# A change to a kernel

A Trainium2 kernel in raw Bass. Each change is traced through the code before it is run; then its result is given, and at the end why.

## The inputs

From the reference program:

~~~python
D_MODEL = 1024
BATCH = 1
SEQ = 256
DEPTH = 2
GRID_W = 64
CTX_LEN = 256
LN_EPS = 1e-5
D_CONV = 512
CONV_WIDTH = 31
N_Q_HEADS = 8
N_KV_HEADS = 2
HEAD_DIM = 64
WINDOW = 128
BLOCK = 128
ROPE_BASE = 10000.0
D_ATTN = N_Q_HEADS * HEAD_DIM
D_KV = N_KV_HEADS * HEAD_DIM
N_MLSTM_HEADS = 4
MLSTM_HEAD_DIM = 128
D_MLSTM = N_MLSTM_HEADS * MLSTM_HEAD_DIM
CHUNK = 64
N_GATE_COLS = 2 * 2 * N_MLSTM_HEADS
N_BRANCHES = 3
IN_SPLITS = (2 * D_CONV, D_ATTN, D_KV, D_KV, D_MLSTM, D_MLSTM, D_MLSTM, D_MLSTM, N_GATE_COLS, N_BRANCHES * D_MODEL)
D_IN = 2 * D_CONV + D_ATTN + 2 * D_KV + 4 * D_MLSTM + N_GATE_COLS + N_BRANCHES * D_MODEL
N_EXPERTS = 16
N_GROUPS = 4
EXPERTS_PER_GROUP = N_EXPERTS // N_GROUPS
TOP_K = 2
D_EXPERT = 512
kernel_name = "hybrid_conv_swa_mlstm_moe_dit"
_drawn_inputs = setup_inputs
def setup_inputs(seed: int = 0) -> dict:
    key = jax.random.key(seed)
    ks = iter(jax.random.split(key, 40))
    f32 = jnp.float32
    def nrm(shape, scale):
        return jax.random.normal(next(ks), shape, f32) * scale
    D = D_MODEL
    beta = (8.0 * DEPTH) ** -0.25
    f_bias = jnp.linspace(3.0, 6.0, N_MLSTM_HEADS, dtype=f32)
    ig_b = nrm((DEPTH, 2, N_MLSTM_HEADS), 0.1)
    fg_b = f_bias + nrm((DEPTH, 2, N_MLSTM_HEADS), 0.1)
    return {
        "x": nrm((BATCH, SEQ, D), 1.0),
        "c": nrm((BATCH, D), 1.0),
        "ctx": nrm((BATCH, CTX_LEN, D), 1.0),
        "c_ctx": nrm((D,), 1.0),
        "ln_in_g": 1.0 + nrm((D,), 0.02),
        "ln_in_b": nrm((D,), 0.02),
        "w_router": nrm((D, N_EXPERTS), D ** -0.5),
        "b_router": nrm((N_EXPERTS,), 0.01),
        "w_mod": nrm((DEPTH, D, 6 * D), D ** -0.5),
        "b_mod": nrm((DEPTH, 6 * D), 0.02),
        "w_in": nrm((DEPTH, D, D_IN), D ** -0.5),
        "conv_w": nrm((DEPTH, CONV_WIDTH, D_CONV), CONV_WIDTH ** -0.5),
        "conv_b": nrm((DEPTH, D_CONV), 0.02),
        "conv_ln_g": 1.0 + nrm((DEPTH, D_CONV), 0.02),
        "conv_ln_b": nrm((DEPTH, D_CONV), 0.02),
        "w_a_out": nrm((DEPTH, D_CONV, D), D_CONV ** -0.5),
        "attn_sink": nrm((DEPTH, N_Q_HEADS), 0.5),
        "w_b_out": nrm((DEPTH, D_ATTN, D), D_ATTN ** -0.5),
        "mlstm_gate_b": jnp.stack([ig_b, fg_b], axis=2),
        "mlstm_norm_g": 1.0 + nrm((DEPTH, D_MLSTM), 0.02),
        "w_c_out": nrm((DEPTH, D_MLSTM, D), D_MLSTM ** -0.5),
        "w_out": nrm((DEPTH, D, D), beta * D ** -0.5),
        "ln1_g": 1.0 + nrm((DEPTH, D), 0.02),
        "ln1_b": nrm((DEPTH, D), 0.02),
        "moe_w_gu": nrm((DEPTH, N_EXPERTS, D, 2 * D_EXPERT), D ** -0.5),
        "moe_w_dn": nrm((DEPTH, N_EXPERTS, D_EXPERT, D), beta * D_EXPERT ** -0.5),
        "ln2_g": 1.0 + nrm((DEPTH, D), 0.02),
        "ln2_b": nrm((DEPTH, D), 0.02),
    }
def setup_inputs(seed=0):
    import zlib
    import numpy as np
    out = dict(_drawn_inputs(seed))
    spreads = {}
    factors = {'conv_b': 6.042,
     'conv_ln_g': 7.382,
     'conv_ln_b': 8.0,
     'attn_sink': 22.82,
     'mlstm_norm_g': 7.351}
    for name, (base, spread) in spreads.items():
        noise = np.random.default_rng([zlib.crc32(name.encode()), seed]).standard_normal(out[name].shape)
        drawn = base * np.exp(spread * noise) if base else spread * noise
        out[name] = __import__('jax').numpy.asarray(drawn.astype(out[name].dtype))
    for name, factor in factors.items():
        out[name] = (out[name] * factor).astype(out[name].dtype)
    return out
~~~

## The kernel

This version passes the check below. Parts that the changes do not touch are left out, as marked.

~~~python
from contextlib import ExitStack
import numpy as np
import concourse.bass as bass
from concourse import mybir
F32 = mybir.dt.float32
ALU = mybir.AluOpType
ACT = mybir.ActivationFunctionType
AX_X = mybir.AxisListType.X
P = 128
D = 1024
KD = D // P
DEPTH = 2
S_LAT, S_CTX = 256, 256
T = S_LAT + S_CTX
TT = T // P
D_CONV, TAPS = 512, 31
PAD = TAPS // 2
CT = D_CONV // P
NQ, NKV, DH = 8, 2, 64
NH, MH = 4, 128
WINDOW, GRID_W, ROPE_BASE = 128, 64, 10000.0
NE, NG, EPG, DE, TOP_K = 16, 4, 4, 512, 2
# ... lines 23 to 28 left out
NS = 6
# ... lines 30 to 34 left out
SH1, SC1, G1, SH2, SC2, G2 = 0, 8, 16, 24, 32, 40
N_MOD = 6 * KD
UNITS = [(h, d) for h in range(NH) for d in range(2)]
def token_tiles(layer):
    return TT if layer < DEPTH - 1 else S_LAT // P
def attention_units(layer):
# ... lines 41 to 46 stand in the diff
        full = [(P, 2 * P)] if d == 0 else []
    elif s == 1:
# ... lines 49 to 63 left out
    return out
def blocks(layer):
# ... lines 66 to 75 stand in the diff
        order += [("v", l), ("ig", l)]
        order += [("qk", l, t) for t in (4, 5, 0, 1, 2, 3)]
# ... lines 78 to 99 stand in the diff
        order += [("g2", l, c) for c in range(4)]
        order += [("count", l)]
# ... lines 102 to 111 left out
    partner = np.arange(P) + np.where(second, -nf, nf)
    perm = np.zeros((P, P), np.float32)
    perm[partner, np.arange(P)] = 1.0
# ... lines 115 to 128 left out
def build(nc, a, out):
    order, place = psum_order()
    with ExitStack() as ctx:
        def sb(name, shape):
            return ctx.enter_context(nc.sbuf_tensor(name, shape, F32))
# ... lines 134 to 136 left out
        arena = sb("arena", [P, KD, T])
        upad = sb("upad", [P, CT, 2, S_LAT + 2 * PAD])
        convT = sb("convT", [P, CT, T])
        qkT = sb("qkT", [P, 6, T])
        v_tok = sb("v_tok", [P, TT, NKV * DH])
# ... lines 142 to 144 left out
        yab = sb("yab", [P, 8, T])
        wgate = sb("wgate", [P, KD, P])
        wrouter = sb("wrouter", [P, KD, NE])
        ident = sb("ident", [P, P])
        perm = sb("perm", [P, P])
        before = sb("before", [P, P])
        block_row = sb("block_row", [1, 32])
        rope = sb("rope", [P, 2, S_LAT])
# ... lines 153 to 160 stand in the diff
        modT = sb("modT", [P, DEPTH, N_MOD, 2])
        gate_bias = sb("gate_bias", [P, DEPTH])
# ... lines 163 to 166 left out
        gate_cols = sb("gate_cols", [P, 8, 64])
# ... lines 168 to 171 left out
        mv = sb("mv", [P, TT, 2])
        sd = sb("sd", [P, TT])
# ... lines 174 to 179 stand in the diff
        r_sel = sb("r_sel", [P, TT, NE])
# ... lines 181 to 197 left out
        n_blocks = [blocks(l) for l in range(DEPTH)]
# ... lines 199 to 204 stand in the diff
        s_buf = arena
        w_buf = arena
# ... lines 207 to 225 left out
        def sem(name):
            return ctx.enter_context(nc.semaphore(name))
        ready = [sem(f"psum_ready{b}") for b in range(BANKS)]
        drained = [sem(f"psum_drained{b}") for b in range(BANKS)]
        loaded = [sem(f"slot_loaded{s}") for s in range(NS)]
        k_copy_loaded = sem("k_copy_loaded")
        setup_loaded = sem("setup_loaded")
        x_loaded = sem("x_loaded")
        ln_loaded = sem("ln_rows_loaded")
        wgate_loaded = sem("wgate_loaded")
# ... lines 236 to 247 stand in the diff
        hc_ready, hsq_ready, hvar, hstd, hn_ready = (sem("head_centered"), sem("head_squares"), sem("head_var"),
                                                     sem("head_std"), sem("head_normed"))
        merged_ready = sem("merged_ready")
        ROLE = {"x0": 0, "x1": 1, "g": 2, "h": 3, "u": 4, "d0": 5, "d1": 6}
        blk_ready = {r: sem(f"block_{r}_ready") for r in ROLE}
        blk_drained = {r: sem(f"block_{r}_drained") for r in ROLE}
# ... lines 254 to 259 left out
        dve_chain, act_chain, out_sent = sem("dve_chain"), sem("act_chain"), sem("out_sent")
        def bank(*key):
            return psum[place[key][0]]
        def wait_ready(eng, *key):
            eng.wait_ge(ready[place[key][0]], place[key][1] + 1)
        def wait_bank(pe, *key):
            if place[key][1] > 0:
                pe.wait_ge(drained[place[key][0]], place[key][1])
        def wait_drained(eng, *key):
            eng.wait_ge(drained[place[key][0]], place[key][1] + 1)
        def ready_of(*key):
            return ready[place[key][0]]
        def drained_of(*key):
            return drained[place[key][0]]
# ... lines 274 to 284 left out
        def slot8(s):
            return ring[:, s, :].rearrange("p (k n) -> p k n", k=KD)
        def slot4(s):
            return ring[:, s, :].rearrange("p (k n) -> p k n", k=FT)
        stream = []
        for l in range(DEPTH):
# ... lines 291 to 299 stand in the diff
            used(("kk", l), ("qk", l, 5))
            for c in range(2):
                used(("q", l, c), ("qk", l, 2 * c + 1))
            for c in range(4):
                used(("mqk", l, c), ("mqk", l, 2 * c + 1))
            for c in range(2):
# ... lines 306 to 311 stand in the diff
                used(("bgb", l, j), ("bgb", l, last))
                used(("bgc", l, j), ("bgc", l, last))
# ... lines 314 to 325 left out
        index = {key: n for n, (key, _, _) in enumerate(stream)}
        def slot_of(*key):
            return index[key] % NS
        def wait_slot(eng, *key):
            eng.wait_ge(loaded[index[key] % NS], 32 * (index[key] // NS + 1))
        block = ctx.enter_context(nc.Block())
        @block.sync
        def _(sp):
            def load(key, offset=None):
                s = index[key] % NS
# ... lines 336 to 342 stand in the diff
                    j = key[2]
                    pairs = [(w8[:, :, g * P:(g + 1) * P],
                              win[l][:, :, C_A + g * D_CONV + j * P:C_A + g * D_CONV + (j + 1) * P]) for g in range(2)]
                elif kind == "v":
                    pairs = [(w8[:, 4 * g:4 * g + 4, 0:P], win[l][:, 4 * g:4 * g + 4, C_V:C_V + P]) for g in range(2)]
                elif kind == "kk":
                    copies = [(w8[:, :, (2 * g + r) * DH:(2 * g + r + 1) * DH],
                               win[l][:, :, C_K + g * DH:C_K + (g + 1) * DH]) for r in range(2) for g in range(NKV)]
                    pairs = copies[0:2]
                    for dst, src in copies[2:4]:
                        sp.dma_start(dst, src).then_inc(k_copy_loaded, 16)
                elif kind in ("q", "mqk", "mv", "mo"):
                    c0 = {"q": C_Q, "mqk": C_MQ, "mv": C_MV, "mo": C_MO}[kind] + 256 * key[2]
                    pairs = [(w8[:, 4 * g:4 * g + 4, :], win[l][:, 4 * g:4 * g + 4, c0:c0 + 256]) for g in range(2)]
                elif kind in ("bga", "bgb", "bgc"):
                    c0 = C_BG + "abc".index(kind[2]) * D + 256 * key[2]
                    pairs = [(w8[:, 4 * g:4 * g + 4, :], win[l][:, 4 * g:4 * g + 4, c0:c0 + 256]) for g in range(2)]
                elif kind == "yab":
                    c = slice(256 * key[2], 256 * key[2] + 256)
                    pairs = [(w8[:, 4 * g:4 * g + 4, :], wbr[l][g][:, :, c]) for g in range(2)]
                elif kind == "yc":
                    c = slice(256 * key[2], 256 * key[2] + 256)
                    pairs = [(w8[:, 2 * g:2 * g + 2, :], wbr[l][2][:, 2 * g:2 * g + 2, c]) for g in range(2)]
                elif kind == "out":
                    c = slice(256 * key[2], 256 * key[2] + 256)
                    pairs = [(w8[:, 4 * g:4 * g + 4, :], wout[l][:, 4 * g:4 * g + 4, c]) for g in range(2)]
                else:
                    e, x = offset, key[3]
                    half = int(x[1])
                    if x[0] == "d":
                        src = a["moe_w_dn"][l, e].rearrange("(k p) n -> p k n", p=P)[:, :, half * 512:half * 512 + 512]
                    else:
                        c = "gu".index(x[0]) * DE
                        src = a["moe_w_gu"][l, e].rearrange("(k p) n -> p k n", p=P)[:, 4 * half:4 * half + 4, c:c + DE]
                    pairs = [(w4[:, 2 * g:2 * g + 2, :], src[:, 2 * g:2 * g + 2, :]) for g in range(2)]
                for dst, src in pairs:
                    sp.dma_start(dst, src).then_inc(loaded[s], 16)
            def load_when_free(key, offset=None):
                n = index[key]
                if n >= NS:
                    sp.wait_ge(stream[n - NS][1], stream[n - NS][2])
                load(key, offset)
            def load_tokens(l, b, u):
                sp.dma_start(x_blk[:, u, :], xs[bass.ds(b * CAP, CAP), :]).then_inc(x_blk_loaded[u], 16)
            def expert(b):
                return sp.value_load(expert_id[0:1, bass.ds(b, 1)], min_val=0, max_val=NE - 1)
            keys = [key for key, _, _ in stream]
            at = 0
# ... lines 391 to 405 stand in the diff
                    e = expert(0)
                    for x in ("g0", "g1", "u0", "u1"):
                        load_when_free(("moe", l, 0, x), e)
                    sp.wait_ge(scattered, 16 * sum(2 * token_tiles(x) for x in range(l + 1)))
# ... lines 410 to 469 left out
        def _(pool):
# ... lines 471 to 510 left out
            for l in range(DEPTH):
# ... lines 512 to 515 left out
                for typ in range(2):
                    for d in range(2):
                        c = C_MG + 8 * d + 4 * typ
# ... lines 519 to 525 stand in the diff
                    for u, (b0, b1) in enumerate(((0, nb // 2), (nb // 2, nb))):
                        pool.dma_start(rows[:, b0:b1, :], zeros.unsqueeze(1).broadcast_to([P, b1 - b0, D]))\
                            .then_inc(y_stored[u], 16)
                for which, (g, b) in enumerate((("ln1_g", "ln1_b"), ("ln2_g", "ln2_b"))):
                    if which == 0:
                        wait_ready(pool, "bgc", l, KD - 1)
# ... lines 532 to 544 left out
        n_att = [0, len(attention_units(0)), len(attention_units(0)) + len(attention_units(1))]
        @block.tensor
        def _(pe):
            def mm(dst, lhsT, rhs, start=True, stop=True):
                return nc.tensor.matmul(dst, lhsT, rhs, start=start, stop=stop)
            def done(ins, *key):
                ins.then_inc(ready_of(*key), 1)
            pe.wait_ge(setup_loaded, SETUP)
            prep = bank("prep")
            n_small = N_MOD + 12
# ... lines 555 to 561 stand in the diff
                    last = nc.tensor.transpose(prep[:, o:o + TAPS], cw_rows[:, l, j * P:(j + 1) * P],
                                               ident[0:TAPS, 0:TAPS])
            done(last, "prep")
# ... lines 565 to 589 stand in the diff
                        wait_bank(pe, which and "tr2" or "tr1", l, k)
# ... lines 591 to 599 left out
                def by_channel(w, cols, width, *key):
                    wait_bank(pe, *key)
                    for k in range(KD):
                        last = mm(bank(*key)[:, 0:width], w[:, k, cols:cols + P], uT[:, k, 0:width], k == 0, k == KD - 1)
                    done(last, *key)
# ... lines 605 to 627 left out
                for t in range(6):
                    wait_drained(pe, "qk", l, t)
                    wait_bank(pe, "perm", l, t)
                    done(mm(bank("perm", l, t)[:, 0:S_LAT], perm[:, :], qkT[:, t, 0:S_LAT]), "perm", l, t)
                for c in range(4):
# ... lines 633 to 639 stand in the diff
                        for h in range(tiles // 2):
                            wait_bank(pe, kind, l, c, h)
                            for t in (2 * h, 2 * h + 1):
                                for k in range(KD):
# ... lines 644 to 665 stand in the diff
                    if i < len(units):
                        qt, h = units[i]
                        k0, k1 = key_range(qt)
# ... lines 669 to 681 left out
                    if 0 <= i - 3 < len(units):
                        m = i - 3
                        qt, h = units[m]
                        k0, k1 = key_range(qt)
                        if m == 0:
                            wait_drained(pe, "v", l)
# ... lines 688 to 698 stand in the diff
                    for h in range(TT // 2):
                        wait_drained(pe, "mv", l, c, h)
                for i in range(len(UNITS) + 2):
# ... lines 702 to 713 left out
                    if 0 <= i - 2 < len(UNITS):
# ... lines 715 to 717 left out
                        for half in range(nt // 2):
                            wait_bank(pe, "hv", l, m, half)
                            for t in (2 * half, 2 * half + 1):
                                tiles = scan_tiles(t, d)
                                for s in tiles:
                                    o = (t % 2) * (MH + 1)
                                    last = mm(bank("hv", l, m, half)[:, o:o + MH + 1],
# ... lines 725 to 730 stand in the diff
                    for t in range(nt):
# ... lines 732 to 744 stand in the diff
                    wab, wc = slot8(slot_of("yab", l, j // 2)), slot8(slot_of("yc", l, j // 2))
                    for key, w, k0, y, y0 in (("ya", wab, 0, yab, 0), ("yb", wab, 4, yab, 4), ("yc_", wc, 0, yc, 0)):
# ... lines 747 to 750 left out
                        for k in range(4):
                            last = mm(bank(key, l, j)[:, 0:n], w[:, k0 + k, cols:cols + P], y[:, y0 + k, 0:n],
# ... lines 753 to 758 stand in the diff
                        for j in range(4):
                            last = mm(bank(*key)[:, j * P:(j + 1) * P],
                                      modT[:, l, first + 4 * (c % 2) + j, c // 2:c // 2 + 1].broadcast_to([P, P]),
                                      ident[:, :])
# ... lines 763 to 772 stand in the diff
                                last = mm(bank("out", l, c, h)[:, (t % 2) * 256:(t % 2 + 1) * 256],
# ... lines 774 to 866 left out
        def _(act):
            chain = [0]
            def link(ins):
                chain[0] += 1
                ins.then_inc(act_chain, 1)
                act.wait_ge(act_chain, chain[0])
# ... lines 873 to 875 left out
            def norm_std(first, tiles):
                act.wait_ge(ln_var, first)
                f(sd[:, 0:tiles], mv[:, 0:tiles, 1], ACT.Sqrt, bias=eps[:, :]).then_inc(ln_std, 1)
            act.wait_ge(consts_set, 1)
            norm_std(1, TT)
# ... lines 881 to 887 stand in the diff
                        wait_ready(act, key, l, k)
# ... lines 889 to 894 left out
                for j in range(CT):
# ... lines 896 to 898 left out
                    f(arena[:, 4 + j % 2, 0:n], bank("gate", l, j)[:, 0:n], ACT.Sigmoid).then_inc(drained_of("gate", l, j), 1)
                wait_ready(act, "v", l)
                f(v_tok[:, :, :], bank("v", l)[:, :].rearrange("p (t d) -> p t d", t=TT), ACT.Copy)\
                    .then_inc(drained_of("v", l), 1)
                for t in (4, 5, 0, 1, 2, 3):
# ... lines 904 to 909 stand in the diff
                    f(mqk[:, t, 0:w], bank("mqk", l, t)[:, 0:w], ACT.Copy,
                      scale=1.0 if t < 4 else K_SCALE).then_inc(drained_of("mqk", l, t), 1)
                for c in range(2):
                    for h in range(TT // 2):
                        wait_ready(act, "mv", l, c, h)
                        key = ("mv", l, c, h)
# ... lines 916 to 921 stand in the diff
                        wait_ready(act, *key)
                        f(mo_tok[:, 2 * h:2 * h + 2, 2 * c:2 * c + 2, :],
                          bank(*key)[:, :].rearrange("p (t g d) -> p t g d", t=2, g=2), ACT.Sigmoid)\
# ... lines 925 to 932 stand in the diff
                for j in range(CT):
                    f(yab[:, j, 0:n], convT[:, j, 0:n], ACT.Silu, bias=smallT[:, l, N_MOD + 8 + j:N_MOD + 9 + j],
                      scale=smallT[:, l, N_MOD + 4 + j:N_MOD + 5 + j]).then_inc(ya_ready, 1)
# ... lines 936 to 941 left out
                for i in range(len(units) + 2):
# ... lines 943 to 950 left out
                    if 0 <= i - 2 < len(units):
                        m = i - 2
                        k0, k1 = key_range(units[m][0])
                        wait_ready(act, "PT", l, m)
                        if m >= 2:
# ... lines 956 to 961 stand in the diff
                    act.wait_ge(tri_ready, len(UNITS) * l + i + 1)
# ... lines 963 to 1027 left out
        def _(dve):
            v = nc.vector
            chain = [0]
            def link(ins):
                chain[0] += 1
                ins.then_inc(dve_chain, 1)
                dve.wait_ge(dve_chain, chain[0])
# ... lines 1035 to 1042 left out
            wait_ready(dve, "prep")
            prep = bank("prep")
            v.tensor_copy(smallT[:, :, :], prep[:, 0:120].rearrange("p (l c) -> p l c", l=DEPTH))
            v.tensor_copy(cT[:, :, :], prep[:, 120:136].rearrange("p (c k) -> p k c", c=2)).then_inc(c_ready, 1)
# ... lines 1047 to 1052 stand in the diff
                    link(v.bn_stats(st[:, t, 6:12], H[:, t, 512:1024]))
                    last = v.bn_aggr(mv[:, t, :], st[:, t, :])
# ... lines 1055 to 1058 left out
                for t in range(tiles):
                    link(v.tensor_scalar(H[:, t, :], H[:, t, :], mv[:, t, 0:1], rstd[:, t:t + 1], ALU.subtract, ALU.mult))
                    link(v.tensor_tensor(H[:, t, :], H[:, t, :], ln_g, ALU.mult))
                    v.tensor_tensor(H[:, t, :], H[:, t, :], ln_b, ALU.add).then_inc(h_ready, 1)
            dve.wait_ge(x_loaded, 32)
            layer_norm(0, TT)
            for l in range(DEPTH):
# ... lines 1066 to 1078 stand in the diff
                        wait_ready(dve, key, l, k)
                        for c in range(max(1, tiles // 2)):
# ... lines 1081 to 1099 left out
                for w in range(TAPS):
                    for j in range(CT):
                        src = upad[:, j, 0:streams, w:w + S_LAT]
# ... lines 1103 to 1108 left out
                    if w < TAPS - 1:
# ... lines 1110 to 1122 stand in the diff
                    .then_inc(drained_of("mean", l), 1)
                wait_drained(dve, "var", l)
                link(v.reciprocal(yab[:, 0, 0:n], yab[:, 0, 0:n]))
                v.tensor_tensor(convT[:, :, 0:n], convT[:, :, 0:n],
                                yab[:, 0:1, 0:n].broadcast_to([P, CT, n]), ALU.mult).then_inc(scaled_ready, 1)
# ... lines 1128 to 1150 left out
                link(v.tensor_tensor(grow[0:64, 3, :], grow[0:64, 3, :], grow[0:64, 0, :], ALU.add))
                link(v.tensor_scalar(grow[0:64, 0, :], grow[0:64, 0, :], -1.0, None, ALU.mult))
# ... lines 1153 to 1162 stand in the diff
                        qt, h = units[i]
                        k0, k1 = key_range(qt)
# ... lines 1165 to 1168 left out
                        if k0 == 0:
                            ins = v.scalar_tensor_tensor(s_buf[:, b, :], bank("S", l, i)[:, :], A_SCALE, band[:, qt, :],
                                                         ALU.mult, ALU.add)
                        else:
                            ins = v.tensor_scalar(s_buf[:, b, k0:k1], bank("S", l, i)[:, k0:k1], A_SCALE, None, ALU.mult)
# ... lines 1174 to 1178 left out
                    if 0 <= i - 1 < len(units):
                        m = i - 1
                        b = m % 3
# ... lines 1182 to 1197 stand in the diff
                    wait_ready(dve, "bm", l, i)
# ... lines 1199 to 1214 left out
                def outputs(i):
                    h, d = UNITS[i]
                    r = 32 * d + h
                    for half in range(nt // 2):
# ... lines 1219 to 1225 left out
                        for t in range(2):
                            dst = hacc[:, 2 * half + t, h, :]
                            src = b[:, t * (MH + 1):t * (MH + 1) + MH]
                            if d == 0:
                                last = v.tensor_scalar(dst, src, den[:, 2, t:t + 1], None, ALU.mult)
                            else:
                                last = v.scalar_tensor_tensor(dst, src, den[:, 2, t:t + 1], dst, ALU.mult, ALU.add)
# ... lines 1233 to 1246 stand in the diff
                link(v.tensor_scalar(hs[:, 0], hs[:, 0], 1.0 / MH, None, ALU.mult))
# ... lines 1248 to 1250 left out
                v.tensor_reduce(hs[:, 1], hsq[:, 0:nt], AX_X, ALU.add).then_inc(hvar, 1)
# ... lines 1252 to 1259 left out
                for j in range(KD):
                    for b, (key, gkey) in enumerate((("ya", "bga"), ("yb", "bgb"), ("yc_", "bgc"))):
# ... lines 1262 to 1264 left out
                        v.tensor_tensor(dst, bank(key, l, j)[:, 0:n], sig[:, 3 * (j % 2) + b, 0:n], ALU.mult)\
                            .then_inc(drained_of(key, l, j), 1)
# ... lines 1267 to 1269 left out
                        if b == 2:
# ... lines 1271 to 1278 stand in the diff
                        key = ("out", l, c, h)
# ... lines 1280 to 1415 left out
~~~

## The check

Each version is built for the chip and then run in the instruction-level simulator with its race detector on. The run must end, and the outputs must be finite and agree with the reference within bounds. A version can fail by a data race, a semaphore race, a deadlock, NaN or inf, wrong values, a read of memory that it has not written, or a refusal by the build. The simulator fills memory that was never written with NaN and refuses most reads of bytes that still belong to an earlier tile.

## Change 1, to the kernel above

~~~diff
--- before.py
+++ after.py
@@ -41,6 +41,11 @@
     return [(qt, h) for qt in range(token_tiles(layer)) for h in range(NQ)]
 def key_range(qt):
     return (0, T) if qt < S_LAT // P else (S_LAT, T)
+MOD_FIRST = 8
+def later_modulation(layer):
+    if layer:
+        return []
+    return [(0, n) for n in range(MOD_FIRST, N_MOD // 2)] + [(1, n) for n in range(N_MOD // 2)]
 def scan_ranges(s, d, n):
     lat, ctx = (0, 2 * P), None
     if s == 0:
@@ -66,10 +71,10 @@
     tokens = token_tiles(layer) * P
     return (TOP_K * tokens - NE) // CAP + NE
 def psum_order():
-    order = [("prep",)]
+    order = [("prep",)] + [("mod", 0, n) for n in range(MOD_FIRST)]
     for l in range(DEPTH):
         nt = token_tiles(l)
-        order += [("mod", l)]
+        later = later_modulation(l)
         order += [("tr1", l, k) for k in range(KD)]
         for j in range(CT):
             order += [("val", l, j), ("gate", l, j)]
@@ -78,22 +83,31 @@
         order += [("perm", l, t) for t in range(6)]
         order += [("mqk", l, t) for t in range(8)]
         order += [("mv", l, c, h) for c in range(2) for h in range(TT // 2)]
+        order += [("mean", l)]
         order += [("mo", l, c, h) for c in range(2) for h in range(nt // 2)]
-        order += [("mean", l), ("var", l), ("cols", l)]
+        order += [("var", l)]
         n = len(attention_units(l))
         for i in range(n + 3):
             order += [("S", l, i)] if i < n else []
             order += [("PT", l, i - 2)] if 0 <= i - 2 < n else []
             order += [("PV", l, i - 3)] if 0 <= i - 3 < n else []
+            order += [("mod",) + later[i]] if i < len(later) and i < n else []
+        order += [("yb_rows", l, t) for t in range(nt)]
+        order += [("cols", l)]
+        later = later[n:]
         n = len(UNITS)
         for i in range(n + 2):
             order += [("bm", l, i)] if i < n else []
             order += [("st", l, i - 1, s) for s in range(TT)] if 0 <= i - 1 < n else []
             order += [("hv", l, i - 2, t) for t in range(nt // 2)] if 0 <= i - 2 < n else []
+            order += [("mod",) + later[i]] if i < len(later) else []
+        order += [("bga", l, 0), ("bgb", l, 0), ("bgc", l, 0)]
         order += [("yc", l, h) for h in range(NH)]
-        order += [(b, l, j) for j in range(KD) for b in ("bga", "bgb", "bgc", "ya", "yb", "yc_")]
+        for j in range(KD):
+            order += [(b, l, j) for b in ("bga", "bgb", "bgc")] if j else []
+            order += [(b, l, j) for b in ("ya", "yb", "yc_")]
         order += [("g1", l, c) for c in range(4)]
-        order += [("out", l, c, h) for c in range(4) for h in range(nt // 2)]
+        order += [("out", l, c, h) for h in range(nt // 2) for c in range(4)]
         order += [("tr2", l, k) for k in range(KD)]
         order += [("router", l)]
         order += [("nat", l, t, h) for t in range(nt) for h in range(2)]
@@ -153,8 +167,6 @@
         band = sb("band", [P, 2, T])
         tri = sb("tri", [P, 2, P])
         ones_mean = sb("ones_mean", [P, P])
-        small_rows = sb("small_rows", [N_MOD + 12, DEPTH, P])
-        c_rows = sb("c_rows", [16, P])
         smallT = sb("smallT", [P, DEPTH, N_MOD + 12])
         cT = sb("cT", [P, KD, 2])
         cwT = sb("cwT", [P, DEPTH, CT, TAPS])
@@ -174,6 +186,7 @@
         rstd = sb("rstd", [P, TT])
         a_max = sb("a_max", [P, 3, 2])
         a_sum = sb("a_sum", [P, 3, 4])
+        a_rden = sb("a_rden", [P, 4, 1])
         den = sb("den", [P, 3, 2])
         hstat = sb("hstat", [P, 4, TT * NH])
         r_sc = sb("r_sc", [P, TT, NE])
@@ -199,6 +212,8 @@
         xs = nc.dram_tensor("xs", [(n_blocks[0] + 2) * CAP, D], F32).ap()
         ys = nc.dram_tensor("ys", [n_blocks[0] * CAP, D], F32).ap()
         cw_rows = arena[0:TAPS, 0:DEPTH, :]
+        small_rows = arena[0:N_MOD + 12, 2, 0:DEPTH * P].rearrange("r (l c) -> r l c", l=DEPTH)
+        c_rows = arena[0:16, 3, 0:P]
         flat = arena[:, :, :].rearrange("p a b -> p (a b)")
         sq = flat[:, 0:CT * T].rearrange("p (a b) -> p a b", a=CT)
         grow = arena
@@ -236,12 +251,12 @@
         wgate_cleared = sem("wgate_cleared")
         consts_set = sem("consts_set")
         c_ready = sem("c_ready")
-        mod_slot_used = sem("mod_slot_used")
         h_ready = sem("h_ready")
         ln_var, ln_std = sem("ln_var"), sem("ln_std")
         conv_ready, sq_ready, scaled_ready, ya_ready = (sem("conv_ready"), sem("conv_squares"), sem("conv_scaled"),
                                                         sem("ya_ready"))
         rope_ready = sem("rope_ready")
+        yb_done = sem("attention_done")
         gate_x, gate_l, gate_m, gate_em = sem("gate_negabs"), sem("gate_softplus"), sem("gate_m"), sem("gate_exp_m")
         s_ready, p_exp, p_ready = sem("scores_ready"), sem("probs_exp"), sem("probs_ready")
         tri_ready = sem("tri_ready")
@@ -291,9 +306,8 @@
             nt = token_tiles(l)
             def used(key, last):
                 stream.append((key, ready_of(*last), place[last][1] + 1))
-            for n in range(N_MOD // 2 - 1):
-                stream.append((("mod", l, n), mod_slot_used, l * (N_MOD // 2 - 1) + n + 1))
-            used(("mod", l, N_MOD // 2 - 1), ("mod", l))
+            for n in range(MOD_FIRST if l == 0 else 0):
+                used(("mod", l, n), ("mod", l, n))
             for j in range(CT):
                 used(("a", l, j), ("gate", l, j))
             used(("v", l), ("v", l))
@@ -306,6 +320,8 @@
                 used(("mv", l, c), ("mv", l, c, TT // 2 - 1))
             for c in range(2):
                 used(("mo", l, c), ("mo", l, c, nt // 2 - 1))
+            for x in later_modulation(l):
+                used(("mod",) + x, ("mod",) + x)
             for j in range(KD // 2):
                 last = 2 * j + 1
                 used(("bga", l, j), ("bga", l, last))
@@ -336,7 +352,7 @@
                 w8, w4 = slot8(s), slot4(s)
                 kind, l = key[0], key[1]
                 if kind == "mod":
-                    n = key[2] if offset is None else offset
+                    n = key[2]
                     src = wmod[l][:, :, bass.ds(n * 256, 256)]
                     pairs = [(w8[:, 0:4, :], src[:, 0:4, :]), (w8[:, 4:8, :], src[:, 4:8, :])]
                 elif kind == "a":
@@ -391,15 +407,7 @@
             while at < len(keys):
                 key = keys[at]
                 l = key[1]
-                if key[0] == "mod":
-                    for n in range(NS):
-                        load_when_free(("mod", l, n))
-                    with sp.Fori(1, N_MOD // 2 // NS) as i:
-                        for n in range(NS):
-                            sp.wait_ge(mod_slot_used, (i - 1) * NS + (l * (N_MOD // 2 - 1) + n + 1))
-                            load(("mod", l, n), i * NS + n)
-                    at += N_MOD // 2
-                elif key[0] == "moe":
+                if key[0] == "moe":
                     nb = n_blocks[l]
                     base = index[("moe", l, 0, "g0")]
                     sp.wait_ge(counted, l + 1)
@@ -519,7 +527,7 @@
                         r = 64 * typ + 32 * d
                         pool.dma_start(wgate[:, :, r:r + NH], win[l][:, :, c:c + NH]).then_inc(wgate_loaded, 16)
                 if l == 0:
-                    wait_ready(pool, "mod", 0)
+                    wait_ready(pool, "mod", 0, MOD_FIRST - 1)
                     pool.wait_ge(zeros_set, 1)
                     rows = xs.rearrange("(b p) d -> p b d", p=P)
                     nb = n_blocks[0] + 2
@@ -555,7 +563,7 @@
             for l in range(DEPTH):
                 nc.tensor.transpose(prep[:, l * n_small:(l + 1) * n_small], small_rows[:, l, :],
                                     ident[0:n_small, 0:n_small])
-            nc.tensor.transpose(prep[:, 120:136], c_rows[:, :], ident[0:16, 0:16])
+            nc.tensor.transpose(prep[:, 120:136], c_rows, ident[0:16, 0:16])
             for l in range(DEPTH):
                 for j in range(CT):
                     o = 136 + (l * CT + j) * TAPS
@@ -565,25 +573,20 @@
             for l in range(DEPTH):
                 nt = token_tiles(l)
                 n = nt * P
-                pe.wait_ge(c_ready, 2)
-                wait_bank(pe, "mod", l)
-                b = bank("mod", l)
-                def modulation(i, last_iteration):
-                    for j in range(NS):
-                        m = index[("mod", l, j)]
-                        pe.wait_ge(loaded[m % NS], i * 32 + 32 * (m // NS + 1))
-                        w = slot8(m % NS)
-                        for half in range(2):
-                            for k in range(KD):
-                                last = mm(b[:, bass.ds(i * (4 * NS) + (4 * j + 2 * half), 2)],
-                                          w[:, k, half * P:(half + 1) * P], cT[:, k, :], k == 0, k == KD - 1)
-                        if last_iteration and j == NS - 1:
-                            done(last, "mod", l)
-                        else:
-                            last.then_inc(mod_slot_used, 1)
-                with pe.Fori(0, N_MOD // 2 // NS - 1) as i:
-                    modulation(i, False)
-                modulation(N_MOD // 2 // NS - 1, True)
+                def modulation(m, x):
+                    wait_slot(pe, "mod", m, x)
+                    wait_bank(pe, "mod", m, x)
+                    w = slot8(slot_of("mod", m, x))
+                    for half in range(2):
+                        for k in range(KD):
+                            last = mm(bank("mod", m, x)[:, 2 * half:2 * half + 2], w[:, k, half * P:(half + 1) * P],
+                                      cT[:, k, :], k == 0, k == KD - 1)
+                    done(last, "mod", m, x)
+                if l == 0:
+                    pe.wait_ge(c_ready, 2)
+                    for x in range(MOD_FIRST):
+                        modulation(0, x)
+                later = later_modulation(l)
                 def transposes(which, tiles):
                     first = h_base[2 * l + which] - (TT if (l, which) == (0, 0) else token_tiles(l - 1 + which))
                     for k in range(KD):
@@ -633,7 +636,8 @@
                     wait_slot(pe, "mqk", l, c)
                     for g in range(2):
                         by_channel(slot8(slot_of("mqk", l, c)), g * P, n if c < 2 else T, "mqk", l, 2 * c + g)
-                for kind, tiles in (("mv", TT), ("mo", nt)):
+                for kind, tiles, norm, src, src_ready in (("mv", TT, "mean", convT, conv_ready),
+                                                          ("mo", nt, "var", sq, sq_ready)):
                     for c in range(2):
                         wait_slot(pe, kind, l, c)
                         w = slot8(slot_of(kind, l, c))
@@ -644,22 +648,11 @@
                                     last = mm(bank(kind, l, c, h)[:, (t % 2) * 256:(t % 2 + 1) * 256],
                                               uT[:, k, t * P:(t + 1) * P], w[:, k, :], k == 0, k == KD - 1)
                             done(last, kind, l, c, h)
-                pe.wait_ge(conv_ready, l + 1)
-                wait_bank(pe, "mean", l)
-                for j in range(CT):
-                    last = mm(bank("mean", l)[:, 0:n], ones_mean[:, :], convT[:, j, 0:n], j == 0, j == CT - 1)
-                done(last, "mean", l)
-                pe.wait_ge(sq_ready, l + 1)
-                wait_bank(pe, "var", l)
-                for j in range(CT):
-                    last = mm(bank("var", l)[:, 0:n], ones_mean[:, :], sq[:, j, 0:n], j == 0, j == CT - 1)
-                done(last, "var", l)
-                pe.wait_ge(gate_em, l + 1)
-                wait_bank(pe, "cols", l)
-                for i in range(8):
-                    src = grow[0:64, 5 if i < 4 else 6, (i % 4) * P:(i % 4 + 1) * P]
-                    last = nc.tensor.transpose(bank("cols", l)[:, i * 64:(i + 1) * 64], src, ident[0:64, 0:64])
-                done(last, "cols", l)
+                    pe.wait_ge(src_ready, l + 1)
+                    wait_bank(pe, norm, l)
+                    for j in range(CT):
+                        last = mm(bank(norm, l)[:, 0:n], ones_mean[:, :], src[:, j, 0:n], j == 0, j == CT - 1)
+                    done(last, norm, l)
                 units = attention_units(l)
                 pe.wait_ge(rope_ready, 6 * (l + 1))
                 for i in range(len(units) + 3):
@@ -688,11 +681,26 @@
                         wait_drained(pe, "PT", l, m)
                         wait_bank(pe, "PV", l, m)
                         g = h // 4
-                        r = DH * (h % 2)
                         for kt in range(k0 // P, k1 // P):
-                            last = mm(bank("PV", l, m)[r:r + DH, 0:P], v_tok[:, kt, g * DH:(g + 1) * DH],
-                                      s_buf[:, 3 + m % 2, kt * P:(kt + 1) * P], kt == k0 // P, kt == k1 // P - 1)
+                            last = mm(bank("PV", l, m)[:, 0:DH], s_buf[:, 3 + m % 2, kt * P:(kt + 1) * P],
+                                      v_tok[:, kt, g * DH:(g + 1) * DH], kt == k0 // P, kt == k1 // P - 1)
                         done(last, "PV", l, m)
+                    if i < min(len(later), len(units)):
+                        modulation(*later[i])
+                for t in range(nt):
+                    wait_bank(pe, "yb_rows", l, t)
+                    wait_drained(pe, "PV", l, NQ * (t + 1) - 1)
+                    for c in range(4):
+                        last = nc.tensor.transpose(bank("yb_rows", l, t)[:, c * P:(c + 1) * P],
+                                                   convT[:, t, c * P:(c + 1) * P], ident[:, :])
+                    done(last, "yb_rows", l, t)
+                later = later[len(units):]
+                pe.wait_ge(gate_em, l + 1)
+                wait_bank(pe, "cols", l)
+                for i in range(8):
+                    src = grow[0:64, 5 if i < 4 else 6, (i % 4) * P:(i % 4 + 1) * P]
+                    last = nc.tensor.transpose(bank("cols", l)[:, i * 64:(i + 1) * 64], src, ident[0:64, 0:64])
+                done(last, "cols", l)
                 for t in range(8):
                     wait_drained(pe, "mqk", l, t)
                 for c in range(2):
@@ -725,6 +733,14 @@
                                               w_buf[:, 4 * (m % 2) + s, t * P:(t + 1) * P],
                                               mv_tok[:, s, h, :], s == tiles[0], s == tiles[-1])
                             done(last, "hv", l, m, half)
+                    if i < len(later):
+                        modulation(*later[i])
+                def branch_gates(j):
+                    for b in ("bga", "bgb", "bgc"):
+                        if j % 2 == 0:
+                            wait_slot(pe, b, l, j // 2)
+                        by_channel(slot8(slot_of(b, l, j // 2)), (j % 2) * P, n, b, l, j)
+                branch_gates(0)
                 pe.wait_ge(hn_ready, l + 1)
                 for h in range(NH):
                     wait_bank(pe, "yc", l, h)
@@ -732,13 +748,12 @@
                         last = nc.tensor.transpose(bank("yc", l, h)[:, t * P:(t + 1) * P], hacc[:, t, h, :], ident[:, :])
                     done(last, "yc", l, h)
                 pe.wait_ge(ya_ready, CT * (l + 1))
-                wait_drained(pe, "PV", l, len(units) - 1)
+                for t in range(nt):
+                    wait_drained(pe, "yb_rows", l, t)
                 for j in range(KD):
                     cols = (j % 2) * P
-                    for b in ("bga", "bgb", "bgc"):
-                        if j % 2 == 0:
-                            wait_slot(pe, b, l, j // 2)
-                        by_channel(slot8(slot_of(b, l, j // 2)), cols, n, b, l, j)
+                    if j:
+                        branch_gates(j)
                     if j % 2 == 0:
                         wait_slot(pe, "yab", l, j // 2)
                         wait_slot(pe, "yc", l, j // 2)
@@ -753,6 +768,8 @@
                                       k == 0, k == 3)
                         done(last, key, l, j)
                 def gate_rows(which, first):
+                    for x in range(first // 2, first // 2 + 4):
+                        wait_drained(pe, "mod", l, x)
                     for c in range(4):
                         key = ("g1" if which == 0 else "g2", l, c)
                         wait_bank(pe, *key)
@@ -763,10 +780,11 @@
                         done(last, *key)
                 gate_rows(0, G1)
                 pe.wait_ge(merged_ready, KD * (l + 1))
-                for c in range(4):
-                    wait_slot(pe, "out", l, c)
-                    w = slot8(slot_of("out", l, c))
-                    for h in range(nt // 2):
+                for h in range(nt // 2):
+                    for c in range(4):
+                        if h == 0:
+                            wait_slot(pe, "out", l, c)
+                        w = slot8(slot_of("out", l, c))
                         wait_bank(pe, "out", l, c, h)
                         for t in (2 * h, 2 * h + 1):
                             for k in range(KD):
@@ -881,7 +899,8 @@
             for l in range(DEPTH):
                 nt = token_tiles(l)
                 n = nt * P
-                wait_drained(act, "mod", l)
+                for x in range(MOD_FIRST):
+                    wait_drained(act, "mod", l, x)
                 def modulate(which, key, tiles):
                     sh, sc = (SH1, SC1) if which == 0 else (SH2, SC2)
                     for k in range(1, KD, 2):
@@ -904,6 +923,10 @@
                     w = T if t >= 4 else n
                     wait_ready(act, "qk", l, t)
                     f(qkT[:, t, 0:w], bank("qk", l, t)[:, 0:w], ACT.Copy).then_inc(drained_of("qk", l, t), 1)
+                for t in range(6):
+                    wait_ready(act, "perm", l, t)
+                    f(arena[:, t // 2, (t % 2) * S_LAT:(t % 2 + 1) * S_LAT], bank("perm", l, t)[:, 0:S_LAT], ACT.Copy)\
+                        .then_inc(drained_of("perm", l, t), 1)
                 for t in range(8):
                     w = n if t < 4 else T
                     wait_ready(act, "mqk", l, t)
@@ -916,6 +939,8 @@
                         f(mv_tok[:, 2 * h:2 * h + 2, 2 * c:2 * c + 2, 0:MH],
                           bank(*key)[:, :].rearrange("p (t g d) -> p t g d", t=2, g=2), ACT.Copy)\
                             .then_inc(drained_of(*key), 1)
+                wait_drained(act, "mean", l)
+                f(sq[:, :, 0:n], convT[:, :, 0:n], ACT.Square).then_inc(sq_ready, 1)
                 for c in range(2):
                     for h in range(nt // 2):
                         key = ("mo", l, c, h)
@@ -925,8 +950,6 @@
                             .then_inc(drained_of(*key), 1)
                 for u in range(2):
                     act.wait_ge(y_stored[u], 16)
-                wait_drained(act, "mean", l)
-                f(sq[:, :, 0:n], convT[:, :, 0:n], ACT.Square).then_inc(sq_ready, 1)
                 wait_ready(act, "var", l)
                 f(yab[:, 0, 0:n], bank("var", l)[:, 0:n], ACT.Sqrt, bias=eps[:, :]).then_inc(drained_of("var", l), 1)
                 act.wait_ge(scaled_ready, l + 1)
@@ -956,6 +979,10 @@
                             wait_ready(act, "PV", l, m - 2)
                         f(s_buf[:, 3 + m % 2, k0:k1], bank("PT", l, m)[:, k0:k1], ACT.Copy)\
                             .then_inc(drained_of("PT", l, m), 1)
+                for t in range(nt):
+                    wait_ready(act, "yb_rows", l, t)
+                    f(yab[:, 4:8, t * P:(t + 1) * P], bank("yb_rows", l, t)[:, :].rearrange("p (c q) -> p c q", c=4),
+                      ACT.Copy).then_inc(drained_of("yb_rows", l, t), 1)
                 for i in range(len(UNITS)):
                     h, d = UNITS[i]
                     r = 32 * d + h
@@ -1047,6 +1074,9 @@
             v.tensor_copy(cwT[:, :, :, :], prep[:, 136:136 + 8 * TAPS].rearrange("p (l j w) -> p l j w", l=DEPTH, j=CT))\
                 .then_inc(drained_of("prep"), 1)
             dve.wait_ge(drained_of("prep"), 1)
+            for sc in (SC1, SC2):
+                last = v.tensor_scalar(smallT[:, :, sc:sc + KD], smallT[:, :, sc:sc + KD], 1.0, None, ALU.add)
+            link(last)
             def layer_norm(which, tiles):
                 for t in range(tiles):
                     v.bn_stats(st[:, t, 0:6], H[:, t, 0:512])
@@ -1066,13 +1096,18 @@
                 nt = token_tiles(l)
                 n = nt * P
                 streams = nt // 2
-                wait_ready(dve, "mod", l)
-                link(v.tensor_tensor(modT[:, l, :, :], bank("mod", l)[:, 0:2 * N_MOD].rearrange("p (m c) -> p m c", c=2),
-                                     smallT[:, l, 0:N_MOD].unsqueeze(2).broadcast_to([P, N_MOD, 2]), ALU.add))
-                v.tensor_scalar(modT[:, l, SC1:SC1 + 8, :], modT[:, l, SC1:SC1 + 8, :], 1.0, None, ALU.add)
-                v.tensor_scalar(modT[:, l, SC2:SC2 + 8, :], modT[:, l, SC2:SC2 + 8, :], 1.0, None, ALU.add)\
-                    .then_inc(drained_of("mod", l), 1)
-                wait_drained(dve, "mod", l)
+                def modulation(m, x):
+                    wait_ready(dve, "mod", m, x)
+                    v.tensor_tensor(modT[:, m, 2 * x:2 * x + 2, :],
+                                    bank("mod", m, x)[:, 0:4].rearrange("p (m c) -> p m c", c=2),
+                                    smallT[:, m, 2 * x:2 * x + 2].unsqueeze(2).broadcast_to([P, 2, 2]), ALU.add)\
+                        .then_inc(drained_of("mod", m, x), 1)
+                if l == 0:
+                    for x in range(MOD_FIRST):
+                        modulation(0, x)
+                later = later_modulation(l)
+                for x in range(MOD_FIRST):
+                    wait_drained(dve, "mod", l, x)
                 def modulate(which, key, tiles):
                     sh, sc = (SH1, SC1) if which == 0 else (SH2, SC2)
                     for k in range(0, KD, 2):
@@ -1110,13 +1145,12 @@
                         link(last)
                 last.then_inc(conv_ready, 1)
                 for t in range(6):
-                    wait_ready(dve, "perm", l, t)
-                    v.tensor_tensor(arena[:, 6, 0:S_LAT], bank("perm", l, t)[:, 0:S_LAT], rope[:, 1, :], ALU.mult)\
-                        .then_inc(drained_of("perm", l, t), 1)
+                    wait_drained(dve, "perm", l, t)
+                    partner = arena[:, t // 2, (t % 2) * S_LAT:(t % 2 + 1) * S_LAT]
+                    v.tensor_tensor(partner, partner, rope[:, 1, :], ALU.mult)
                     link(v.tensor_tensor(qkT[:, t, 0:S_LAT], qkT[:, t, 0:S_LAT], rope[:, 0, :], ALU.mult))
-                    v.tensor_tensor(qkT[:, t, 0:S_LAT], qkT[:, t, 0:S_LAT], arena[:, 6, 0:S_LAT], ALU.add)\
-                        .then_inc(rope_ready, 1)
-                    dve.wait_ge(rope_ready, 6 * l + t + 1)
+                    v.tensor_tensor(qkT[:, t, 0:S_LAT], qkT[:, t, 0:S_LAT], partner, ALU.add).then_inc(rope_ready, 1)
+                dve.wait_ge(rope_ready, 6 * (l + 1))
                 wait_ready(dve, "mean", l)
                 v.tensor_tensor(convT[:, :, 0:n], convT[:, :, 0:n],
                                 bank("mean", l)[:, 0:n].unsqueeze(1).broadcast_to([P, CT, n]), ALU.subtract)\
@@ -1153,10 +1187,6 @@
                 reorder(negM_tok[:, :], grow[0:64, 0, :], True)
                 reorder(grow[0:64, 5, :], grow[0:64, 2, :], True)
                 reorder(grow[0:64, 4, :], grow[0:64, 3, :], True).then_inc(gate_m, 1)
-                wait_ready(dve, "cols", l)
-                v.tensor_copy(gate_cols[:, :, :], bank("cols", l)[:, :].rearrange("p (i r) -> p i r", i=8))\
-                    .then_inc(drained_of("cols", l), 1)
-                wait_drained(dve, "cols", l)
                 units = attention_units(l)
                 for i in range(len(units) + 3):
                     if i < len(units):
@@ -1182,16 +1212,23 @@
                         k0, k1 = key_range(units[m][0])
                         dve.wait_ge(p_exp, n_att[l] + m + 1)
                         link(v.tensor_tensor(a_sum[:, b, 2:3], a_sum[:, b, 0:1], a_sum[:, b, 1:2], ALU.add))
-                        link(v.reciprocal(a_sum[:, b, 3:4], a_sum[:, b, 2:3]))
-                        v.tensor_scalar(s_buf[:, b, k0:k1], s_buf[:, b, k0:k1], a_sum[:, b, 3:4], None, ALU.mult)\
-                            .then_inc(p_ready, 1)
+                        v.reciprocal(a_rden[:, m % 4, :], a_sum[:, b, 2:3]).then_inc(p_ready, 1)
                     if 0 <= i - 3 < len(units):
                         m = i - 3
                         qt, h = units[m]
-                        r = slice(DH * (h % 2), DH * (h % 2) + DH)
                         wait_ready(dve, "PV", l, m)
-                        v.tensor_copy(yab[r, 4 + h // 2, qt * P:(qt + 1) * P], bank("PV", l, m)[r, 0:P])\
-                            .then_inc(drained_of("PV", l, m), 1)
+                        dve.wait_ge(p_ready, n_att[l] + m + 1)
+                        if m == 0:
+                            dve.wait_ge(ya_ready, CT * (l + 1))
+                        v.tensor_scalar(convT[:, qt, h * DH:(h + 1) * DH], bank("PV", l, m)[:, 0:DH],
+                                        a_rden[:, m % 4, :], None, ALU.mult).then_inc(drained_of("PV", l, m), 1)
+                    if i < min(len(later), len(units)):
+                        modulation(*later[i])
+                later = later[len(units):]
+                wait_ready(dve, "cols", l)
+                v.tensor_copy(gate_cols[:, :, :], bank("cols", l)[:, :].rearrange("p (i r) -> p i r", i=8))\
+                    .then_inc(drained_of("cols", l), 1)
+                wait_drained(dve, "cols", l)
                 def triangles(i):
                     h, d = UNITS[i]
                     r = 32 * d + h
@@ -1233,14 +1270,14 @@
                         last.then_inc(drained_of("hv", l, i, half), 1)
                         wait_drained(dve, "hv", l, i, half)
                 for i in range(len(UNITS) + 2):
-                    if i == 0:
-                        dve.wait_ge(ya_ready, CT * (l + 1))
                     if i < len(UNITS):
                         triangles(i)
                     if 0 <= i - 1 < len(UNITS):
                         weights(i - 1)
                     if 0 <= i - 2 < len(UNITS):
                         outputs(i - 2)
+                    if i < len(later):
+                        modulation(*later[i])
                 hs = hstat[:, :, 0:NH * nt].rearrange("p a (t h) -> p a t h", t=nt)
                 hv = hacc[:, 0:nt]
                 link(v.tensor_reduce(hs[:, 0], hv, AX_X, ALU.add))
@@ -1271,8 +1308,8 @@
                             v.tensor_tensor(merged[:, j, 0:n], merged[:, j, 0:n], sig[:, 6, 0:n], ALU.add)\
                                 .then_inc(merged_ready, 1)
                             dve.wait_ge(merged_ready, l * KD + j + 1)
-                for c in range(4):
-                    for h in range(nt // 2):
+                for h in range(nt // 2):
+                    for c in range(4):
                         if (c, h) == (0, 0):
                             for x in range(4):
                                 wait_drained(dve, "g1", l, x)
~~~

### Trace

1. Hunks in order.
 - `later_modulation`: 16 + 24 pairs for layer 0, none for layer 1.
 - `psum_order`: `mod` split per slice, `mean` moved before `mo`, `yb_rows` added, `cols` after attention, gates of j=0 before `yc`, `out` h-outer.
 - Buffers: `small_rows` and `c_rows` become views of `arena`; `a_rden` is new.
 - Semaphores and stream: `mod_slot_used` removed, `yb_done` added; 8 early `mod` keys, 40 later ones after `mo`.
 - SP: the `mod` loop is removed. Pool: its wait moves to `mod` slice 7.
 - PE: `modulation`, `mean`/`var` placement, PV orientation, `yb_rows`, `cols`, `branch_gates`, gate-row waits, `out` order.
 - ACT: `perm` copies, earlier Square, `yb_rows` copies.
 - DVE: the +1 goes into `smallT`, modulation per slice, rope, `a_rden`, PV into `convT`, later `cols`, `ya_ready` wait moved.

2. Counts of modulation. `N_MOD // 2` = 24. The early slices 0..7 fill `modT` columns 0..15, which are SH1 and SC1. The later list has 40 entries. Layer 0 has 4*8 = 32 units, so trips 0..31 take entries 0..31, and the UNITS loop of 10 trips takes the last 8, (1,16)..(1,23). PE and DVE both use `i < min(len(later), len(units))`, and then slice the list. `psum_order` gives the same. Layer 1 gets an empty list. Nothing is dropped.

3. Can the weight stream disagree with PE? Keys run `mo`, 40 `mod`, then `bga`. PE takes all 40 before `branch_gates(0)`. Each slot is released by `ready_of` of its own slice. With h outer, the four `out` slots must be resident together; NS is 6, so they fit. The `used` line for `out` is left out.

4. Aliased setup rows. `cw_rows` takes arena slots 0 and 1 on 31 partitions, `small_rows` slot 2 columns 0..255 on 60, `c_rows` slot 3 columns 0..127 on 16. They are disjoint. The loads still count to SETUP, which PE awaits. ACT's first printed write in this arena range is the `perm` copy into slots 0..2, after `perm` ready, so after PE's prep transposes. The gate sigmoid uses slots 4 and 5.

5. Scale bias. `smallT[:, :, sc:sc + KD]` gets +1 once for each of SC1 and SC2 and both layers, after the wait on drained prep. `link(last)` completes it before any slice add. The old +1 on `modT` is gone, so there is no double add. Each slice reads bank columns 0:4 as (m, c), matching PE's `2 * half`. The second half's start clears written bits only after the first half's group has ended, and the Trainium skill (PSUM) says only bits are cleared, not data.

6. Readers of `modT`. DVE and ACT wait for slices 0..7. `gate_rows` with G1=16 waits 8..11, and with G2=40 waits 20..23. SH2 and SC2 are slices 12..19; their readers follow `tr2`, whose PE transposes follow `h_ready` from DVE, issued after those slices. Ordered.

7. Rope. ACT copies `perm` t into slot `t // 2`, half `t % 2`: t=0 slot 0 low, t=3 slot 1 high, t=5 slot 2 high. DVE waits drained, multiplies in place, and the linked `qkT` multiply completes after it in the same strict queue. PE's read of `qkT` for `perm` is before ready, so before DVE's write. Square then overwrites slots 0..3, only after `mean` is drained, which DVE does after the rope. Closed.

8. Can PE, ACT and DVE lock around `mean`? PE: mv, wait `conv_ready`, mean, mo, wait `sq_ready`, var. ACT: qk, perm, mqk, mv, wait mean drained, Square, mo. DVE: conv, rope (needs ACT perm), mean. The mo matmuls reuse banks drained by earlier ACT or DVE work, and no edge points back.

9. Square now precedes ACT's waits on `y_stored`. Does that wait guard `arena`? The location of `zeros` is left out. The wait still stands before the write of `yab[:, 0, 0:n]`, and the earlier sigmoid already wrote arena without it. No conflict can be shown from the printed lines.

10. Attention values. PT holds unnormalised probabilities, keys on partitions. `matmul(bank[:, 0:DH], s_buf[...], v_tok[...])` gives queries by 64 channels. DVE multiplies by `a_rden[:, m % 4, :]`, one value per query partition. m=0 is written at trip 1, read at trip 3, and its slot is rewritten by m=4 at trip 5. The wait on `p_ready` at m+1 covers the read after write. `p_ready` follows DVE's wait on `p_exp`, so PE's transpose sees ACT's exponentials.

11. `convT` as destination. At m=0 DVE waits `ya_ready`, so the Silu reads are over; Square and the mean matmul are earlier. Column `h * DH` maps to block h//2, row 64*(h%2) after the transpose, which is the old `yab` layout. PE waits drained PV of unit 8(t+1)-1: 7, 15, 23, 31. ACT copies into `yab[:, 4:8]`, and PE waits for each `yb_rows` drain before the branch products.

12. Might `hacc` share `convT`, given the old `ya_ready` wait before UNITS? The declaration is left out. Even so, DVE reaches UNITS only after `cols` is ready, and PE issues `cols` after the `yb_rows` transposes. PE matmuls complete in program order per the Trainium skill (TensorE), so that reuse is ordered.

13. `cols` is later: do `grow` rows 5 and 6 survive? Attention writes slots 0..2 and 3..4 only. The removed DVE wait on `cols` also covered ACT's gate exponentials. Row 4 is the last row DVE hands over with `gate_m`; ACT itself overwrites slot 4 later, behind its wait on `PT` ready. The exact ACT exp line is left out; if it read row 0 or 1, one of DVE's first two `s_buf` writes could race. The names show rows 4 and 5 as the handed rows, which leaves a small risk.

14. Banks in the loops. Attention uses four allocations a trip; `S` of trip i waits at most on work DVE finishes in trip i-2 if eight banks rotate. UNITS uses 1+4+2+1 = 8; trip i+1 waits on drains of trip i, all reachable. `branch_gates(0)` adds three before four `yc`, still seven live. Its new early ready could let ACT write `sig` before `hn_ready`; ACT's head work for std comes after `hvar`, hence after DVE's `hsq` reads. ACT's exact order there is left out.

15. Forecast. Every printed new access has an ordering edge, and layouts and counts agree. The riskiest access is DVE's PV write into `convT`, closed by `dve.wait_ge(ya_ready, CT * (l + 1))` before and by the `cols` wait for reuse after. Remaining risk is a race through left-out aliases. A pass is expected.

Verdict before the run: it passes the check (chance of passing: 77 in 100).

### Result

The version failed with a data race.

~~~text
RaceCondition: Single-core race (core 0)
WRITE(arena) without proper synchronization with prior op READ(arena) which is DVE instruction #223, but this WRITE is only synchronized with DVE instructions through #222.
Prior Instruction I-7498 : DVE TensorCopy wait:S[dve_chain]>=62 out=[dt.float32@negM_tok_set:[[512, 32], [1, 256]]] in=[dt.float32@arena_set+256:[[4096, 32], [1, 256]]] 
Current Instruction I-7511 : DVE TensorScalarPtr wait:S[psum_ready1]>=8 out=[dt.float32@arena_set:[[4096, 128], [1, 512]]] in=[dt.float32@psum1_set:[[512, 128], [1, 512]], 0.125, dt.float32@band_set:[[1024, 128], [1, 512]]] op0=AluOpType.mult reverse0=False op1=AluOpType.add reverse1=False apply_transpose=False is_tensor_scalar_addr=False is_scalar_tensor_tensor=True is_tensor_tensor_scan=False negate_second_output=False  update:S[psum_drained1]++1
~~~

## Trying a fix

The message sets DVE's copy #223, which reads `arena` row 0 (32 partitions, elements 256 to 511) into `negM_tok`, against DVE's first `scalar_tensor_tensor` into `s_buf[:, b, :]`, row 0. Both names are `arena`. The write is ordered only through #222; its `psum_ready1` wait does not reach #223. Step 13 suspected the removed `cols` wait, but looked for an ACT reader of rows 0 and 1. That wait ordered DVE's own copies too: `gate_m`, ACT, `gate_em`, PE's `cols`, DVE. Moving `wait_ready(dve, "cols", l)` behind attention set the fault off. `reorder(grow[0:64, 5, :], grow[0:64, 2, :], True)` leaves row 2 exposed likewise. A repair can complete these reads before attention. Waiting for `gate_em` does so, likely through ACT's left-out `gate_m` wait, and covers ACT's gate reads too.

~~~diff
--- before.py
+++ after.py
@@ -1188,4 +1188,5 @@
                 reorder(grow[0:64, 5, :], grow[0:64, 2, :], True)
                 reorder(grow[0:64, 4, :], grow[0:64, 3, :], True).then_inc(gate_m, 1)
+                dve.wait_ge(gate_em, l + 1)
                 units = attention_units(l)
                 for i in range(len(units) + 3):
~~~

The new wait stands before the first `s_buf` write and uses PE's own count, `l + 1`. It restores the part of the old chain that ordered rows 0 to 2, while `cols` stays after attention. No deadlock is expected: the old DVE wait for `cols` at this place needed `gate_em` already. No memory is added. The remaining risk is a second race through left-out aliases or the new order of branch gates and outputs. Chance of passing: 80 in 100.

The patched version passed the check.

The run confirms the wait at this place. The patched version was not run on a chip. It cures the reported fault but orders more than that fault needs: `gate_m` already follows these reads, while `gate_em` also holds DVE for ACT's gate work. ACT's wait for `gate_m` and its increment of `gate_em` stand in left-out lines, so that link was guessed. "leaves row 2 exposed likewise" is false if b follows `m % 3`: trip 1's `link` on `a_sum` completes that read first.

## Why change 1 failed

The rule is the check's: program order on DVE does not count as synchronisation, so here the copy's read needs a wait or an explicit drain before its bytes are overwritten. Before the change, DVE's drained wait on `cols` gave it, on a copy queued behind the reorders.

On a chip harm is unlikely (not run). The Trainium skill gives a strict FIFO (PSUM, TensorE) and measures staleness for read after write with nothing between (VectorE). Here a later write follows a read, with the other reorders between them.

The trace in hindsight. Step 13 went wrong. It asked only what the moved `cols` wait meant for ACT, and blamed a left-out ACT line for the "small risk". It never listed DVE's own unacknowledged reads. The diff's context prints three reorders, of which the first reads `grow[0:64, 0, :]` and only the last has `.then_inc(gate_m, 1)`. The printed `grow = arena` and `s_buf = arena`, with the write to `s_buf[:, b, :]`, show the shared buffer, and the printed lines show no DVE wait between the last reorder and that write.

Step 15's "Every printed new access has an ordering edge" looks only at new accesses. Both raced lines are old, and the change took away the wait between them, so its forecast of a pass was wrong. Its "Remaining risk is a race through left-out aliases" is false too: this alias is printed. Steps 7 and 12 also lean on queue order, but there a later instruction of the same queue carries an increment that is waited for, so they hold. The recounts in steps 2, 10 and 11 hold.

To carry over. When a wait is moved or removed in raw Bass, list the reads and writes that it ordered, those of the waiting engine included. Check that each is still known to be complete before a later access that conflicts with it on the same bytes, under whatever name.
